# Decode temporaries carved out of the prompt's output accumulator slot, with the decode step moved in the block order and its partial sums packed by partition

A Trainium2 kernel in Tile, reviewed for correctness before it was run.

## The reference

~~~python
import math
import jax, jax.numpy as jnp
from jax import lax
import numpy as np
D_MODEL = 1024
BATCH = 1
SEQ = 2048
DEPTH = 1
DEC_BATCH = 8
DEC_SEQ = 4
PAST_LEN = 16384
PAGE_SIZE = 128
A_HEAD_DIM = 64
A_HEADS = D_MODEL // A_HEAD_DIM
A_WIDTH = A_HEADS * A_HEAD_DIM
A_DECAY_LORA = 64
A_ICL_LORA = 64
A_GN_EPS = 64e-5
B_HEADS = 4
B_QK_DIM = D_MODEL // 8
B_V_DIM = 2 * B_QK_DIM
B_QK_WIDTH = B_HEADS * B_QK_DIM
B_V_WIDTH = B_HEADS * B_V_DIM
RET_CHUNK = 128
ROPE_BASE = 10000.0
LN_EPS = 1e-5
SHIFT_WIDTH = 3 * A_WIDTH + A_DECAY_LORA + A_ICL_LORA
IN_SPLITS = (A_WIDTH, A_WIDTH, A_WIDTH, A_DECAY_LORA, A_ICL_LORA,
             A_WIDTH,
             B_QK_WIDTH, B_QK_WIDTH, B_V_WIDTH, B_V_WIDTH,
             D_MODEL, D_MODEL)
IN_WIDTH = sum(IN_SPLITS)
DEEPNORM_ALPHA = (2.0 * DEPTH) ** 0.25
DEEPNORM_BETA = (8.0 * DEPTH) ** -0.25
kernel_name = 'rwkv7_retention_gated_hybrid_step'
def _split(p, sizes):
    out, o = [], 0
    for s in sizes:
        out.append(p[..., o:o + s])
        o += s
    return out
def _norm(x, eps):
    xf = x.astype(jnp.float32)
    m = jnp.mean(xf, axis=-1, keepdims=True)
    v = jnp.mean(jnp.square(xf - m), axis=-1, keepdims=True)
    return ((xf - m) * lax.rsqrt(v + eps)).astype(x.dtype)
def _rotary(x, pos):
    half = x.shape[-1] // 2
    theta = 1.0 / (ROPE_BASE ** jnp.linspace(0.0, 1.0, half, dtype=jnp.float32))
    ang = pos[:, None] * theta[None, :]
    cos = jnp.cos(ang)[None, :, None, :].astype(x.dtype)
    sin = jnp.sin(ang)[None, :, None, :].astype(x.dtype)
    x1, x2 = x[..., :half], x[..., half:]
    return jnp.concatenate([x1 * cos - x2 * sin, x1 * sin + x2 * cos], axis=-1)
def _rwkv7_recurrence(s0, r, w, k, v, kk, a):
    def step(s, inp):
        r_t, w_t, k_t, v_t, kk_t, a_t = inp
        s_kk = jnp.einsum('nhvk,nhk->nhv', s, kk_t)
        s = (s * w_t[:, :, None, :] - s_kk[..., None] * (kk_t * a_t)[:, :, None, :]
             + v_t[..., None] * k_t[:, :, None, :])
        return s, jnp.einsum('nhvk,nhk->nhv', s, r_t)
    xs = tuple(jnp.swapaxes(t, 0, 1) for t in (r, w, k, v, kk, a))
    s, y = lax.scan(step, s0, xs)
    return s, jnp.swapaxes(y, 0, 1)
def _retention_chunk(s, q, k, v, log_gamma):
    L = q.shape[2]
    idx = jnp.arange(L, dtype=jnp.float32)
    diff = idx[:, None] - idx[None, :]
    decay = jnp.exp(jnp.maximum(diff, 0.0)[None] * log_gamma[:, None, None]) * (diff >= 0)[None]
    scores = jnp.einsum('nhid,nhjd->nhij', q, k) * decay[None]
    inner = jnp.einsum('nhij,nhje->nhie', scores, v)
    cross = jnp.einsum('nhid,nhde->nhie', q, s) * jnp.exp((idx[None, :] + 1.0) * log_gamma[:, None])[None, :, :, None]
    k_dec = k * jnp.exp((L - 1.0 - idx)[None, :] * log_gamma[:, None])[None, :, :, None]
    s_new = s * jnp.exp(L * log_gamma)[None, :, None, None] + jnp.einsum('nhjd,nhje->nhde', k_dec, v)
    return s_new, inner + cross
def _retention(s0, q, k, v):
    n, t = q.shape[0], q.shape[1]
    log_gamma = jnp.log1p(-jnp.exp2(-5.0 - jnp.arange(B_HEADS, dtype=jnp.float32)))
    L = RET_CHUNK if t % RET_CHUNK == 0 else t
    nc = t // L
    def blocks(z):
        return z.reshape(n, nc, L, B_HEADS, z.shape[-1]).transpose(1, 0, 3, 2, 4)
    def body(s, qkv):
        return _retention_chunk(s, qkv[0], qkv[1], qkv[2], log_gamma)
    s, o = lax.scan(body, s0, (blocks(q), blocks(k), blocks(v)))
    return s, o.transpose(1, 0, 3, 2, 4).reshape(n, t, B_HEADS, B_V_DIM)
def _layer(x, c, shift_prev, s_wkv, s_ret, pos0,
           w_ada, b_ada, w_in, mu_shift, w0, w_decay_up, a0, w_icl_up, k_k, k_a, r_k,
           gn_a_gain, gn_a_bias, w_out, ln_gain, ln_bias):
    n, t, _ = x.shape
    dt = x.dtype
    ada = jax.nn.silu(c) @ w_ada + b_ada
    shift_c, scale_c, gate_c = _split(ada, (D_MODEL, D_MODEL, D_MODEL))
    u = x * (1.0 + scale_c[:, None, :]) + shift_c[:, None, :]
    proj = u @ w_in
    p_sh = proj[..., :SHIFT_WIDTH]
    prev = jnp.concatenate([shift_prev[:, None, :].astype(dt), p_sh[:, :-1]], axis=1)
    p_mix = p_sh + (prev - p_sh) * mu_shift
    new_shift = p_sh[:, -1]
    r, k, v, wd, ad = _split(p_mix, IN_SPLITS[:5])
    z_a, q_b, k_b, v_b, z_b, g_a, g_b = _split(proj[..., SHIFT_WIDTH:], IN_SPLITS[5:])
    w_log = -jax.nn.softplus(-(w0 + jnp.tanh(wd) @ w_decay_up)) - 0.5
    decay = jnp.exp(-jnp.exp(w_log.astype(jnp.float32)))
    a = jax.nn.sigmoid(a0 + ad @ w_icl_up)
    hs = (n, t, A_HEADS, A_HEAD_DIM)
    kk = (k * k_k).reshape(hs).astype(jnp.float32)
    kk = kk / jnp.maximum(jnp.sqrt(jnp.sum(kk * kk, axis=-1, keepdims=True)), 1e-12)
    k_mod = k * (1.0 + (a - 1.0) * k_a)
    f32 = lambda z: z.reshape(hs).astype(jnp.float32)
    r_h, k_h, v_h, a_h = f32(r), f32(k_mod), f32(v), f32(a)
    s_wkv_new, y_a = _rwkv7_recurrence(s_wkv.astype(jnp.float32), r_h, decay.reshape(hs), k_h, v_h, kk, a_h)
    y_a = _norm(y_a, A_GN_EPS).reshape(n, t, A_WIDTH).astype(dt) * gn_a_gain + gn_a_bias
    bonus = (jnp.sum(r_h * k_h * r_k.astype(jnp.float32), axis=-1, keepdims=True) * v_h).reshape(n, t, A_WIDTH)
    o_a = (y_a + bonus.astype(dt)) * jax.nn.silu(z_a)
    pos = jnp.arange(t, dtype=jnp.float32) + pos0
    q_h = _rotary(q_b.reshape(n, t, B_HEADS, B_QK_DIM), pos).astype(jnp.float32)
    k_hb = _rotary(k_b.reshape(n, t, B_HEADS, B_QK_DIM), pos).astype(jnp.float32) * (B_QK_DIM ** -0.5)
    v_hb = v_b.reshape(n, t, B_HEADS, B_V_DIM).astype(jnp.float32)
    s_ret_new, y_b = _retention(s_ret.astype(jnp.float32), q_h, k_hb, v_hb)
    o_b = _norm(y_b, LN_EPS).reshape(n, t, B_V_WIDTH).astype(dt) * jax.nn.silu(z_b)
    merged = jax.nn.sigmoid(g_a) * o_a + jax.nn.sigmoid(g_b) * o_b
    sub = merged @ w_out
    y = _norm(DEEPNORM_ALPHA * x + gate_c[:, None, :] * sub, LN_EPS) * ln_gain + ln_bias
    return y, new_shift, s_wkv_new, s_ret_new
def setup_inputs(seed: int = 0) -> dict:
    key = jax.random.key(seed)
    ks = jax.random.split(key, 24)
    def nrm(k, shape, s):
        return jax.random.normal(k, shape, jnp.float32) * s
    col_scale = np.ones((IN_WIDTH,), np.float32)
    col_scale[2 * A_WIDTH:3 * A_WIDTH] = DEEPNORM_BETA
    vb0 = SHIFT_WIDTH + A_WIDTH + 2 * B_QK_WIDTH
    col_scale[vb0:vb0 + B_V_WIDTH] = DEEPNORM_BETA
    w0_base = jnp.tile(jnp.linspace(-6.5, -1.5, A_HEAD_DIM, dtype=jnp.float32), A_HEADS)
    return {
        'x_prompt': nrm(ks[0], (BATCH, SEQ, D_MODEL), 1.0),
        'x_sample': nrm(ks[1], (DEC_BATCH, DEC_SEQ, D_MODEL), 1.0),
        'c_prompt': nrm(ks[2], (BATCH, D_MODEL), 1.0),
        'c_sample': nrm(ks[3], (DEC_BATCH, D_MODEL), 1.0),
        'state_shift': nrm(ks[4], (DEPTH, DEC_BATCH, SHIFT_WIDTH), 1.0),
        'state_wkv': nrm(ks[5], (DEPTH, DEC_BATCH, A_HEADS, A_HEAD_DIM, A_HEAD_DIM), 1.0),
        'state_ret': nrm(ks[6], (DEPTH, DEC_BATCH, B_HEADS, B_QK_DIM, B_V_DIM), 0.3),
        'w_ada': nrm(ks[7], (DEPTH, D_MODEL, 3 * D_MODEL), 0.5 * D_MODEL ** -0.5),
        'b_ada': nrm(ks[8], (DEPTH, 3 * D_MODEL), 0.01),
        'w_in': nrm(ks[9], (DEPTH, D_MODEL, IN_WIDTH), D_MODEL ** -0.5) * jnp.asarray(col_scale),
        'mu_shift': jax.random.uniform(ks[10], (DEPTH, SHIFT_WIDTH), jnp.float32),
        'w0': w0_base[None, :] + nrm(ks[11], (DEPTH, A_WIDTH), 0.1),
        'w_decay_up': nrm(ks[12], (DEPTH, A_DECAY_LORA, A_WIDTH), 0.5 * A_DECAY_LORA ** -0.5),
        'a0': nrm(ks[13], (DEPTH, A_WIDTH), 0.1),
        'w_icl_up': nrm(ks[14], (DEPTH, A_ICL_LORA, A_WIDTH), A_ICL_LORA ** -0.5),
        'k_k': 0.85 + nrm(ks[15], (DEPTH, A_WIDTH), 0.02),
        'k_a': 1.0 + nrm(ks[16], (DEPTH, A_WIDTH), 0.02),
        'r_k': nrm(ks[17], (DEPTH, A_HEADS, A_HEAD_DIM), 0.1),
        'gn_a_gain': 1.0 + nrm(ks[18], (DEPTH, A_WIDTH), 0.02),
        'gn_a_bias': nrm(ks[19], (DEPTH, A_WIDTH), 0.01),
        'w_out': nrm(ks[20], (DEPTH, D_MODEL, D_MODEL), DEEPNORM_BETA * D_MODEL ** -0.5),
        'ln_gain': 1.0 + nrm(ks[21], (DEPTH, D_MODEL), 0.02),
        'ln_bias': nrm(ks[22], (DEPTH, D_MODEL), 0.01),
    }
def reference(x_prompt, x_sample, c_prompt, c_sample, state_shift, state_wkv, state_ret,
              w_ada, b_ada, w_in, mu_shift, w0, w_decay_up, a0, w_icl_up, k_k, k_a, r_k,
              gn_a_gain, gn_a_bias, w_out, ln_gain, ln_bias):
    h_p, h_s = x_prompt, x_sample
    sh_p, wkv_p, ret_p, sh_s, wkv_s, ret_s = [], [], [], [], [], []
    dt_p = x_prompt.dtype
    for l in range(DEPTH):
        params = (w_ada[l], b_ada[l], w_in[l], mu_shift[l], w0[l], w_decay_up[l], a0[l], w_icl_up[l],
                  k_k[l], k_a[l], r_k[l], gn_a_gain[l], gn_a_bias[l], w_out[l], ln_gain[l], ln_bias[l])
        zero_shift = jnp.zeros((BATCH, SHIFT_WIDTH), dt_p)
        zero_wkv = jnp.zeros((BATCH, A_HEADS, A_HEAD_DIM, A_HEAD_DIM), jnp.float32)
        zero_ret = jnp.zeros((BATCH, B_HEADS, B_QK_DIM, B_V_DIM), jnp.float32)
        h_p, s1, s2, s3 = _layer(h_p, c_prompt, zero_shift, zero_wkv, zero_ret, 0, *params)
        h_s, t1, t2, t3 = _layer(h_s, c_sample, state_shift[l], state_wkv[l], state_ret[l], PAST_LEN, *params)
        sh_p.append(s1.astype(dt_p))
        wkv_p.append(s2.astype(dt_p))
        ret_p.append(s3.astype(dt_p))
        sh_s.append(t1.astype(state_shift.dtype))
        wkv_s.append(t2.astype(state_wkv.dtype))
        ret_s.append(t3.astype(state_ret.dtype))
    return (h_p, h_s, jnp.stack(sh_p), jnp.stack(wkv_p), jnp.stack(ret_p),
            jnp.stack(sh_s), jnp.stack(wkv_s), jnp.stack(ret_s))
_drawn_inputs = setup_inputs
def setup_inputs(seed=0):
    import zlib
    import numpy as np
    out = dict(_drawn_inputs(seed))
    spreads = {}
    factors = {'r_k': 16.858,
     'gn_a_gain': 168.984,
     'gn_a_bias': 200.0,
     'ln_gain': 7.498,
     'ln_bias': 42.397}
    for name, (base, spread) in spreads.items():
        noise = np.random.default_rng([zlib.crc32(name.encode()), seed]).standard_normal(out[name].shape)
        drawn = base * np.exp(spread * noise) if base else spread * noise
        out[name] = __import__('jax').numpy.asarray(drawn.astype(out[name].dtype))
    for name, factor in factors.items():
        out[name] = (out[name] * factor).astype(out[name].dtype)
    return out
~~~

## The kernel before

This version passed the check below.

Parts that the change does not touch are left out, as marked.

~~~python
import heapq
import math
from contextlib import ExitStack, contextmanager
import numpy as np
import concourse.bass as bass
import concourse.tile as tile
from concourse import mybir
F32 = mybir.dt.float32
F32R = mybir.dt.float32r
F16 = mybir.dt.float16
I32 = mybir.dt.int32
AF = mybir.ActivationFunctionType
ALU = mybir.AluOpType
AX = mybir.AxisListType
PSUM = bass.MemoryType.PSUM
DRAM = bass.MemoryType.DRAM
MUL, ADD, SUB, MAX = ALU.mult, ALU.add, ALU.subtract, ALU.max
D = 1024
NK = D // 128
SEG = 512
JT = 256
C = JT // 64
HD = 64
NPAIR = 8
NH_B = 4
NDEC = 8
TDEC = 4
ND = NDEC * TDEC
PAST = 16384
SHW = 3200
NSB = SHW // 128
ALPHA = 2.0 ** 0.25
LN_EPS = 1e-5
GN_EPS = 64e-5
CDEC = math.exp(-0.5)
LN2 = math.log(2.0)
NWB, NFX, NT3, NT2, NT5 = 3, 4, 2, 10, 10
STAY = 0.5
WIN = 500
DWIN = 600
SWITCH = 200
AHEAD = 1000000
NOB = 1
BEGIN = "G0 A P0 J R P1 N O G1 S J M00 M01 M10"
ORDER = "P0 J R G0 D P1 N O G1 S J M00 M01 M10"
LAST = "P0 J N P1 J E R G0 G1 S O M00 M01 M10 M11"
INORD = 1
LATE = ()
EARLY = ()
EVICT = 0
NG = 3
DL = 2.55
FIRST = 24, 41, 57, 0, 8
HU = 0
WARM = 0
AH = (((0,0),(1,0)),((2,0),),((3,0),),((4,0),),((0,1),(1,1)),((2,1),),((3,1),),((4,1),))
RUN = 2
UPO = 700
DOFF = 0
JBN = 3, 2, 2, 2, 2
JB=dict(zip(("AR", "W", "UV", "BT", "Z"), JBN))
NPP,NSM = 3,3
VOFF = {}
# ... lines 64 to 67 left out
NVEC = _o
COFF = {}
_o = 0
for _n, _c in (("id", 128), ("ma", 128), ("scan", C * 65), ("rmask", 128),
               ("rcol", 4), ("kcol", 4), ("epsr", 4), ("md", 64), ("rmd", 128), ("kdd", 4), ("epsd", 4),
               ("sq", 8), ("sq32", 256)):
    COFF[_n] = _o
    _o += _c
NCST = _o
def _gammas():
    return np.log1p(-np.exp2(-5.0 - np.arange(NH_B, dtype=np.float32))).astype(np.float64)
def host_constants(seq):
# ... lines 80 to 88 left out
    put("ma", np.tile(np.concatenate([strict, incl], 1), (2, 1)))
# ... lines 90 to 95 left out
    levels = np.tile(np.concatenate(lev, 1), (2, 1)).astype(f)
# ... lines 97 to 101 left out
    put("scan", np.tile(sm.reshape(1, -1), (128, 1)))
# ... lines 103 to 113 left out
    put("md", np.tile(md, (4, 1)))
# ... lines 115 to 120 left out
    put("sq", np.tile(oh, (4, 1)))
    put("sq32", np.tile(oh.T.reshape(1, -1), (128, 1)))
# ... lines 123 to 135 left out
def host_layout(x_prompt, x_sample, c_prompt, c_sample, state_shift, state_wkv, state_ret, w_ada, b_ada, w_in,
                mu_shift, w0, w_decay_up, a0, w_icl_up, k_k, k_a, r_k, gn_a_gain, gn_a_bias, w_out, ln_gain, ln_bias):
    ac = np.ascontiguousarray
    A = np.asarray
# ... lines 140 to 195 left out
_PSTRIDE = 1 << 24
MARG = 0
_LAT = {"PE": {None: 0.20, "PE": -9.0}, "ACT": {None: 0.16, "PE": 0.25 + MARG, "ACT": 0.13}, "DVE": {None: 0.14, "PE": 0.25 + MARG},
        "POOL": {None: 0.08, "PE": 0.20 + MARG}}
_ZERO = np.zeros(1, np.int8)
class View:
    def __init__(self, tile_, v, ops, dt):
        self.t, self.v, self.ops, self.dt = tile_, v, ops, dt
    @property
# ... lines 205 to 231 left out
    def _terms(s):
# ... lines 233 to 243 left out
        return out
    def real(self):
        a = self.t.real
        for op in self.ops:
            a = op(a)
        return a
    def box(self):
# ... lines 251 to 254 left out
        p1, f1 = p0 + 1, f0 + 1
        for n, st in zip(self.v.shape, self.v.strides):
            if st >= _PSTRIDE:
                p1 += (n - 1) * (st // _PSTRIDE)
# ... lines 259 to 261 left out
    def elems(self):
        return int(np.prod(self.v.shape[1:]))
    def row(self):
        return (self.v.__array_interface__["data"][0] - self.t.base) // _PSTRIDE
class VTile:
    def __init__(self, tag, shape, dt, name, whole):
        self.tag, self.shape, self.dt, self.name, self.whole = tag, shape, dt, name, whole
        st, f = [], 1
# ... lines 270 to 273 left out
        self.base = v.__array_interface__["data"][0]
        self.real = None
        self.nops = 0
        self.first = self.last = None
        self.placed = False
        self.free_at = 0.0
        self.reads, self.writes = [], []
        self.view = View(self, v, (), dt)
class Tag:
    def __init__(self, pool, tag, bufs, psum):
        self.pool, self.tag, self.bufs, self.psum = pool, tag, bufs, psum
        self.order, self.next = [], 0
        self.free = [0.0] * bufs
        self.waiting = []
        self.live = set()
    def prepare(self):
        ends, self.conc = [], []
        for i, t in enumerate(self.order):
            t.idx = i
            while ends and ends[0] < t.first.num:
                heapq.heappop(ends)
            heapq.heappush(ends, t.last.num)
            self.conc.append(len(ends))
        self.need = max(self.conc)
        assert self.need <= self.bufs, (self.pool.name, self.tag, self.need)
        self.conc = np.array(self.conc)
    def fits(self, t):
# ... lines 301 to 304 left out
        if self.tag == "ww" and INORD:
            return False
        ahead = sorted([i for i in self.live if i > self.next] + [t.idx])
        j, n = self.next, len(ahead)
        for i in ahead:
            if i > j:
                if n + int(self.conc[j:i].max()) > self.bufs:
                    return False
                j = i
# ... lines 314 to 317 left out
    def place(self, t):
        self.live.add(t.idx)
        t.placed = True
        while self.next < len(self.order) and self.order[self.next].placed:
            self.next += 1
        return self.free.pop(0)
    def release(self, t):
        self.live.discard(t.idx)
        self.free.append(t.free_at)
        self.free.sort()
class VPool:
    def __init__(self, plan, name, bufs, space=None):
        self.plan, self.name, self.bufs, self.space = plan, name, bufs, space
        self.tags = {}
    def tile(self, shape, dt, tag=None, name=None, bufs=None):
        key = tag or name
        if key not in self.tags:
            self.tags[key] = Tag(self, key, bufs or self.bufs, self.space is PSUM)
        t = VTile(self.tags[key], list(shape), dt, name or key, self.space is PSUM)
        return t.view
class Op:
    __slots__ = ("bundle", "eng", "after", "fn", "succ", "npred", "ready", "new", "tiles", "prio", "sig", "num", "occ", "lat", "start", "name", "lab")
_OUTS = ("out", "out_")
_INS = ("in_", "in0", "in1", "lhsT", "rhs", "bias", "scale", "scalar", "scalar1", "scalar2", "identity", "data0", "data1")
class Eng:
    def __init__(self, plan, name):
        self.plan, self.name = plan, name
    def __getattr__(self, method):
        def call(*a, **kw):
            return self.plan.add(self.name, method, a, kw)
        return call
def _big(q):
    return q.shape == (128, 128) and q.dt == "float32r"
class Plan:
    def __init__(self, tc, ctx):
        self.tc, self.nc, self.ctx = tc, tc.nc, ctx
        self.ops, self.pools = [], []
# ... lines 355 to 361 left out
    def bundle(self):
# ... lines 363 to 366 left out
        self.open = None
    def pool(self, name, bufs, space=None):
        p = VPool(self, name, bufs, space)
        self.pools.append(p)
        return p
    def add(self, eng, method, a, kw):
        outs, ins = [], []
        for k, x in list(enumerate(a)) + list(kw.items()):
            if not isinstance(x, View):
                continue
            if (k == 0 and "out" not in kw) or k in _OUTS:
                outs.append(x)
            else:
                ins.append(x)
        op = Op()
        op.after = []
        op.bundle = ()
        op.eng, op.succ, op.npred, op.ready, op.new, op.tiles = eng, [], 0, 0.0, [], []
        op.num = len(self.ops)
        op.prio = op.num + self.prio_off
        if eng in ("DVE", "ACT", "POOL") and any(x.t.whole for x in ins):
            op.prio -= EVICT
        op.sig, op.occ, op.lat = self.cost(eng, method, a, kw, outs, ins)
        preds = {}
        for x in ins:
            b = x.box()
            for q, c in x.t.writes:
                if _meet(b, c):
                    preds[id(q)] = q
        for x in outs:
            b = x.box()
            for lst in (x.t.writes, x.t.reads):
                for q, c in lst:
                    if _meet(b, c):
                        preds[id(q)] = q
        for x in outs:
            b = x.box()
            t = x.t
            t.writes = [e for e in t.writes if not _covers(b, e[1])]
            t.reads = [e for e in t.reads if not _covers(b, e[1])]
            t.writes.append((op, b))
        for x in ins:
            x.t.reads.append((op, x.box()))
        for t in {id(x.t): x.t for x in outs + ins}.values():
            t.nops += 1
            t.last = op
            op.tiles.append(t)
            if t.first is None:
                t.first = op
                op.new.append(t)
                t.tag.order.append(t)
            elif id(t.first) not in preds:
                t.first.after.append(op)
                op.npred += 1
        if self.hold is not None:
            preds[id(self.hold)] = self.hold
        if eng == "SP" and self.queue is not None:
            if self.queue:
                self.queue[-1].after.append(op)
                op.npred += 1
            self.queue.append(op)
        for q in preds.values():
            if q is not op:
                q.succ.append(op)
                op.npred += 1
        if self.open is not None and eng == "PE":
            if self.open:
                head = self.open[0]
                for q in preds.values():
                    if q not in self.open and head not in q.succ:
                        q.succ.append(head)
                        head.npred += 1
                head.after.append(op)
                op.npred += 1
                for t in op.new:
                    t.first = head
                    head.new.append(t)
                op.new = []
            self.open.append(op)
# ... lines 446 to 460 left out
    def cost(self, eng, method, a, kw, outs, ins):
# ... lines 462 to 468 left out
        if eng == "PE":
            r = kw["lhsT"] if "lhsT" in kw else kw["in_"]
            K, M = r.v.shape[0], int(np.prod(r.v.shape[1:]))
# ... lines 472 to 503 left out
    def schedule(self):
# ... lines 505 to 531 left out
        while n < total:
# ... lines 533 to 615 left out
            for g in woken:
                if g.free and g.waiting:
                    w, g.waiting = sorted(g.waiting, key=lambda o: o.prio), []
                    for o in w:
                        offer(o)
# ... lines 621 to 625 left out
            for q in op.succ:
                q.npred -= 1
                q.ready = max(q.ready, end + op.lat.get(q.eng, op.lat[None]))
                if q.npred == 0:
                    offer(q)
        self.span = max(t_eng.values())
        return order
    def choose(self, av, pe, st):
        first = av[0][0]
# ... lines 635 to 639 left out
        if not c:
            c = [(x[0] + SWITCH * pe.lost(x[2].sig), i) for i, x in enumerate(av) if x[0] < first + WIN]
        return min(c)[1]
    def emit(self):
        order = self.schedule()
        real = {}
        for p in self.pools:
            kw = {} if p.space is None else {"space": p.space}
            real[id(p)] = self.ctx.enter_context(self.tc.tile_pool(name=p.name, bufs=p.bufs, **kw))
        with self.tc.manual_schedule():
            for op in order:
                for t in op.new:
                    g = t.tag
                    t.real = real[id(g.pool)].tile(t.shape, t.dt, tag=g.tag, name=t.name, bufs=g.bufs)
                r = op.fn()
                op.name = getattr(getattr(r, "ins", r), "name", None)
        self.order = order
def misfit(tiles):
    done, bad = [], None
    for t in tiles:
        g = t.tag
        if not g.fits(t):
            bad = g
            break
        done.append((g, t, g.next, g.free[0]))
        g.place(t)
# ... lines 666 to 675 left out
class PEOp:
    __slots__ = ("shape", "at", "dt", "passes", "stream", "load")
    def __init__(self, dt, K, M, n, r0, c0):
        part = lambda x: 128 if x > 64 else 64 if x > 32 else 32
        self.shape, self.at, self.dt = (part(K), part(M)), (r0, c0), dt
        self.passes = 2 if dt == "float32" else 1
# ... lines 682 to 690 left out
DRAIN = 0.097
class Array:
    def __init__(self):
        self.shape, self.free, self.start, self.last, self.used, self.passes = None, 0.0, 0.0, 0.0, [], 0
    def lost(self, q):
# ... lines 696 to 713 left out
    def _beside(self, q):
        rows, cols = (max(1, x // 32) for x in q.shape)
        for r, c in self.used:
            if rows == 4 and c == q.at[1] or cols == 4 and r == q.at[0] or (r, c) == q.at:
                return False
        return len(self.used) < (2 if max(q.shape) > 32 else 4)
class Mixer:
    def __init__(self, ctx, tc, i, o, seq, dseg):
# ... lines 722 to 726 left out
        self.dseg = dseg
        pool = pl.pool
        self.cp = pool("cp", 1)
        self.up = pool("up", 1)
        self.ww = pool("ww", NWB)
        self.t5p = pool("t5", NT5)
        self.fxp = pool("fx", NFX)
        self.t3p = pool("t3", NT3)
        self.t2p = pool("t2", NT2)
        self.jb = pool("jb", 2)
        self.j1 = pool("j1", 1)
        self.tn = pool("tn", 4)
        self.drp = pool("drp", 1, space=DRAM)
        self.cache = {}
        self.wfirst = {}
        self.pp = pool("pp", NPP, space=PSUM)
        self.sm = pool("sm", NSM, space=PSUM)
        self.ch = pool("ch", 1, space=PSUM)
        self.yy = pool("yy", 1, space=PSUM)
        self.mg = {}
        self.begin = None
        self.first, self.early, self.turn = {}, {}, []
        self.zf = []
        self.zd = {}
        self.lwop = None
        self.setup()
    def t5(self, shape=(128, 512), dt=F32):
        return self.t5p.tile(list(shape), dt, tag="t5", name="t5")
    def fx(self, shape=(128, 512), dt=F32):
        return self.fxp.tile(list(shape), dt, tag="fx", name="fx")
    def t3(self, shape=(128, JT), dt=F32):
        return self.t3p.tile(list(shape), dt, tag="t3", name="t3")
    def d3(self, shape=(128, JT), dt=F32):
        return self.t2p.tile(list(shape), dt, tag="t2", name="d3")
    def t2(self, shape=(128, JT), dt=F32):
        return self.t2p.tile(list(shape), dt, tag="t2", name="t2")
    def ps(self, shape=(128, 512)):
        return self.sm.tile(list(shape), F32, tag="sm", name="sm")
    def tiny(self, n=16, dt=F32):
        return self.tn.tile([128, n], dt, tag="tn%d%s" % (n, "i" if dt == I32 else ""), name="tn", bufs={72: 1, 48: 2, 8: 2, 128: 3}.get(n, 4))
    def act(self, out, in_, func, bias=0.0, scale=1.0):
        return self.A.activation(out, in_, func, bias=bias, scale=scale)
    def setup(self):
        cp, i, nc = self.cp, self.i, self.nc
        c1 = lambda shape, name, dt=F32: cp.tile(list(shape), dt, name=name)
        cT = c1((128, NK, 9), "cT")
        self.pl.queue = []
        nc.sync.dma_start(out=cT, in_=i["cT"])
        self.vec = c1((128, NVEC), "vec")
        self.cst = c1((128, NCST), "cst")
        self.sct = c1((128, NK, 32), "sct")
        self.G.memset(self.sct, 0.0)
        th = self.tiny(NK * 9).rearrange("p (k n) -> p k n", n=9)
        self.act(th, cT, AF.Tanh, scale=0.5)
        self.V.scalar_tensor_tensor(out=self.sct[:, :, 0:9], in0=th, scalar=1.0, in1=cT, op0=ADD, op1=MUL)
        self.V.tensor_scalar(out=self.sct[:, :, 0:9], in0=self.sct[:, :, 0:9], scalar1=0.5, scalar2=None, op0=MUL)
        self.ident = self.cc("id")
        self.ada = cp.tile([128, 16, 9], F32, name="ada")
        nc.sync.dma_start(out=self.vec, in_=i["vec"])
        ba = self.vv("ba")[:, 8:16]
        self.V.tensor_scalar(out=ba, in0=ba, scalar1=1.0, scalar2=None, op0=ADD)
        z = self.j1.tile([128, 4, D], F32, tag="zt", name="wa")
# ... lines 789 to 795 left out
    def setup2(self):
        self.vdram = self.drp.tile([ND, D], F32, name="vdram")
        self.gdram = self.drp.tile([9, D], F32, name="gdram")
        cp, i, nc = self.cp, self.i, self.nc
        c1 = lambda shape, name, dt=F32: cp.tile(list(shape), dt, name=name)
# ... lines 801 to 836 left out
        self.ddram = self.drp.tile([128, 65, ND], F32, name="ddram")
# ... lines 838 to 864 left out
    def ada_gate(self):
        nc = self.nc
        for c in range(2):
# ... lines 868 to 878 left out
            self.T.matmul(ps, lhsT=self.vv("sel"), rhs=a, start=True, stop=True)
            s = slice(c * 512, (c + 1) * 512)
            g = self.t5()
            nc.sync.dma_start(out=g[0:9], in_=self.i["bg"][:, s].broadcast_to([9, 512]))
            self.V.tensor_tensor(out=g[0:9], in0=ps, in1=g[0:9], op=ADD)
            nc.sync.dma_start(out=self.gdram[:, s], in_=g[0:9])
    def hilo(self, hi, lo, src, eng=None):
        self.A.copy(out=hi, in_=src)
        (eng or self.V).tensor_tensor(out=lo, in0=src, in1=hi.bitcast(F32), op=SUB)
    def uprep(self, s):
        nc = self.nc
        dec = s == self.dseg
        self.uh, self.ul = [], []
        if dec:
            xd = self.d3((128, NK, ND))
            self.pl.hold = self.lwop
            nc.sync.dma_start(out=xd, in_=self.i["xd"])
            self.pl.hold = None
            xv = xd.rearrange("p k (t n) -> p k t n", n=NDEC)
            for e, op in ((8, MUL), (0, ADD)):
                av = self.ada[:, e:e + 8, 1:9].unsqueeze(2).broadcast_to([128, NK, TDEC, NDEC])
                self.V.tensor_tensor(out=xv, in0=xv, in1=av, op=op)
        for k in range(NK):
            if s == 0:
                self.ada_block(k)
            new = self.t5 if s == 0 else self.fx
            x = new()
            nc.sync.dma_start(out=x, in_=self.i["xt"][s, k])
            if s == 0:
                for n, g in AH[k]:
                    self.ahead(n, g)
            u = new()
            self.act(u, x, AF.Identity, bias=self.ada[:, k, 0:1], scale=self.ada[:, 8 + k, 0:1])
            hi = self.up.tile([128, SEG + ND], F32R, tag="uh%d" % k, name="uh")
            lo = self.up.tile([128, SEG + ND], F32R, tag="ul%d" % k, name="ul")
            parts = [(u[:, 0:256], 0), (xd[:, k, :], 256), (u[:, 256:512], 256 + ND)] if dec else [(u, 0)]
            for src, c0 in parts:
                d = slice(c0, c0 + src.shape[1])
                self.V.tensor_copy(out=hi[:, d], in_=src)
                self.V.tensor_tensor(out=lo[:, d], in0=src, in1=hi[:, d].bitcast(F32), op=SUB)
# ... lines 919 to 926 left out
        self.rope = [self.cp.tile([128, 512], F32, tag="rope%d" % j, name="rope") for j in range(2)]
        for j in range(2):
            nc.sync.dma_start(out=self.rope[j], in_=self.i["rope"][s, j])
    def ahead(self, n, g):
        new = lambda tag: self.jb.tile([128, 512], F32R, tag=tag, name="w0", bufs=JB[tag])
        blk = FIRST[n]
        kw = {}
        if n == 2:
            t = self.jb.tile([128, 2, 512], F32R, tag="W", name="w0", bufs=JB["W"])
# ... lines 936 to 940 left out
        if not kw:
            if g == 0:
                self.wfirst[n] = self.ww.tile([128, 2, 2, 512], F32R, tag="ww", name="ww")
            kw = dict(hi=self.wfirst[n][:, g, 0], lo=self.wfirst[n][:, g, 1])
        self.first[blk, g] = self.split(self.i["wf"][blk, g], **kw)
        if g == 0 and n > 2:
            self.early[blk] = (self.ch, self.yy)[n - 3].tile([128, 512], F32, tag=("ch", "yy")[n - 3], name="pp")
# ... lines 948 to 958 left out
    def wpair(self, name, ix, srcs, keep=True, to=None):
        key = (name,) + ix
        w = self.ww.tile([128, 2, 2, 512], F32R, tag="ww", name="ww")
# ... lines 962 to 965 left out
        else:
            for g, src in enumerate(srcs):
                self.split(src, w[:, g, 0], w[:, g, 1])
            if keep:
                self.cache[key] = self.drp.tile([128, 2, 2, 512], F32, name="wc_" + "_".join(map(str, key)))
                self.nc.sync.dma_start(out=self.cache[key], in_=w.bitcast(F32))
        return [(w[:, g, 0], w[:, g, 1]) for g in range(2)]
    def proj(self, s, blk, dst, to=None):
        dec = s == self.dseg
        n = 2 if dec else 1
        pts = [self.early.pop(blk, None) or self.pp.tile([128, 512], F32, tag="pp", name="pp") for _ in range(n)]
# ... lines 977 to 1017 left out
    def lora_seg(self, s):
# ... lines 1019 to 1021 left out
        for w in range(2):
            L = self.j1.tile([128, 512], F32R, tag="lora%d" % w, name="lora")
# ... lines 1024 to 1027 left out
    def lora_weights(self, p):
# ... lines 1029 to 1032 left out
        w = self.jb.tile([128, 4, 128], F32R, tag="lw", name="lw")
# ... lines 1034 to 1036 left out
    def lora_up(self, ps, w, which, cols):
        x = self.lora[which]
        self.T.matmul(ps, lhsT=w[:, which], rhs=x[:, cols], start=True, stop=False)
        self.T.matmul(ps, lhsT=w[:, 2 + which], rhs=x[:, cols], start=False, stop=True)
    def silu_gate(self, s, zb, gb, dz, dg, out):
        for (p, c0, n) in self.proj(s, zb, dz, out):
            t = self.t5()
# ... lines 1044 to 1050 left out
    def rstd(self, var, eps, n, P=128):
        V = self.V
# ... lines 1053 to 1064 left out
    def pair_inputs(self, s, p):
# ... lines 1066 to 1077 left out
        g = self.jb.tile([128, 512], F32, tag="gate", name="gate_t", bufs=NG)
        self.silu_gate(s, 25 + p, 49 + p, 25 + p, 49 + p, g)
        return r, k, v, sq, g, lw
    def prep(self, s, p, j, slot, r, k, v, kn, g, lw):
        V, A, G, T = self.V, self.A, self.G, self.T
# ... lines 1083 to 1101 left out
        P = self.t2((128, C, 65))
        self.act(P, cu, AF.Exp, scale=-0.5 * CDEC)
        PL = self.jb.tile([128, C], F32, tag="PL", name="PL")
# ... lines 1105 to 1107 left out
        AR = self.jb.tile([128, C, 128], F32, tag="AR", name="AR", bufs=JB["AR"])
        BK = self.j1.tile([128, C, 128], F32, tag="BK", name="BK")
# ... lines 1110 to 1116 left out
        for h in range(2):
            R = slice(h * 64, h * 64 + 64)
# ... lines 1119 to 1126 left out
        bv = self.jb.tile([128, JT], F32, tag="bv", name="bv")
        V.tensor_tensor(out=bv, in0=ps[:, 0:JT], in1=v2, op=MUL)
        UV = self.jb.tile([128, C, 2, 64], F32, tag="UV", name="UV", bufs=JB["UV"])
# ... lines 1130 to 1140 left out
        BT = self.jb.tile([128, C, 128], F32, tag="BT", name="BT", bufs=JB["BT"])
        A.copy(out=BT, in_=ps)
        W = self.jb.tile([128, 2, C, 128], F32, tag="W", name="W", bufs=JB["W"])
        ma = self.cc("ma").unsqueeze(1).broadcast_to([128, C, 128])
        HS = (slice(0, 64), slice(64, 128))
# ... lines 1146 to 1151 left out
        for h in range(2):
            R = HS[h]
# ... lines 1154 to 1158 left out
    def half(self, s, p, j, ins):
        if not self.turns:
            self.B16 = self.j1.tile([128, 2 * C, 64], F16, tag="B16", name="B16")
        self.prep(s, p, j, len(self.turns), *ins)
    def solve(self):
        V, A, G, T = self.V, self.A, self.G, self.T
        HS = (slice(0, 64), slice(64, 128))
        ps_, self.turns = self.turns, []
        Q = range(len(ps_))
        N = len(Q) * C
# ... lines 1169 to 1172 left out
        ZX = self.j1.tile([128, 2, 2 * C, 64], F16, tag="ZX", name="ZX")[:, :, 0:N]
        H = self.j1.tile([128, 2 * C, 64], F16, tag="HH", name="HH")[:, 0:N]
        lv = lambda l: self.lev[:, l].unsqueeze(1).broadcast_to([128, N, 64])
        pn = lambda: self.ps().rearrange("p (c t) -> p c t", c=2 * C)[:, 0:N]
        def blocks(name, x):
# ... lines 1178 to 1180 left out
            return t
        def prod(ps, lhs, rhs):
            with self.pl.bundle():
                for c in range(N):
                    T.matmul(ps[:, c], lhsT=lhs[:, c], rhs=self.id16 if rhs is None else rhs[:, c], start=True, stop=True)
        V.tensor_tensor(out=ZX[:, 0], in0=M16, in1=lv(0), op=MUL)
        ZB = blocks("Z", ZX[:, 0])
# ... lines 1188 to 1192 left out
        for l in range(1, 6):
# ... lines 1194 to 1200 left out
            if l < 5:
                ZB = self.bd["Z"][:, 0:N]
# ... lines 1203 to 1213 left out
        Z = self.j1.tile([128, 2 * C, 64], F32, tag="Z", name="Z")[:, 0:N]
        V.tensor_tensor(out=Z, in0=ps, in1=ZX[:, 0], op=ADD)
        Y = self.yy.tile([128, 512], F32, tag="yy", name="yy").rearrange("p (c t) -> p c t", c=2 * C)
# ... lines 1217 to 1219 left out
        for c in range(C):
            cp = self.ch.tile([128, 512], F32, tag="ch", name="ch").rearrange("p (k q t) -> p k q t", k=4, q=2)
            X, U, S = (cp[:, i, 0:len(Q)] for i in range(3))
# ... lines 1223 to 1230 left out
            for q in Q:
                p, AR, W, UV, BT, PL = ps_[q][:6]
                for h in range(2):
                    R = HS[h]
# ... lines 1235 to 1243 left out
            for q in Q:
                UV = ps_[q][3]
# ... lines 1246 to 1256 left out
            for q in Q:
                p, AR, W, UV, BT, PL = ps_[q][:6]
                if c < C - 1:
                    for h in range(2):
                        R = HS[h]
# ... lines 1262 to 1267 left out
        po = self.yy.tile([128, 512], F32, tag="yy", name="po").rearrange("p (q e t) -> p q e t", q=2, e=2)
# ... lines 1269 to 1281 left out
    def merge(self, p, j, g):
        cs = slice(j * JT, (j + 1) * JT)
        A, G, t = self.A, self.G, g[:, cs]
        self.V.tensor_tensor(out=t, in0=t, in1=self.ob[p % 2][:, cs], op=ADD)
        mh, ml = self.mtile(p % 2)
        self.A.copy(out=mh[:, cs], in_=t)
        G.tensor_tensor(out=ml[:, cs], in0=t, in1=mh[:, cs].bitcast(F32), op=SUB)
    def decode(self):
        V, A, G, T, nc = self.V, self.A, self.G, self.T, self.nc
        HS = (slice(0, 64), slice(64, 128))
        b8 = lambda a, n=ND: a.unsqueeze(2).broadcast_to([128, a.shape[1], n])
        vb = lambda name: b8(self.vv(name))
        p8 = lambda a: a.rearrange("p (b t) -> p b t", b=8)
        d8 = lambda: self.d3((128, 8, ND))
        def load(b, n):
            t = self.d3((128, n, ND))
            nc.sync.dma_start(out=t, in_=self.ddram[:, b:b + n])
            return t
        def mixed(b0, nb):
            bs = slice(b0, b0 + nb)
            cur = load(b0, nb)
            nc.sync.dma_start(out=self.o["nss"][:, bs], in_=cur[:, :, ND - NDEC:ND])
            m = self.d3((128, nb, ND))
            self.pl.hold = self.lwop
            nc.sync.dma_start(out=m[:, :, 0:NDEC], in_=self.i["ssh"][:, bs])
            self.pl.hold = None
            V.tensor_tensor(out=m[:, :, NDEC:ND], in0=cur[:, :, 0:ND - NDEC], in1=cur[:, :, NDEC:ND], op=SUB)
            V.tensor_tensor(out=m[:, :, 0:NDEC], in0=m[:, :, 0:NDEC], in1=cur[:, :, 0:NDEC], op=SUB)
            V.tensor_tensor(out=m, in0=m, in1=b8(self.vv("mu")[:, bs]), op=MUL)
            V.tensor_tensor(out=m, in0=m, in1=cur, op=ADD)
            return m
        lo = mixed(24, 1)[:, 0]
        turn = self.pl.ops[-1]
        A.activation(lo[0:64], lo[0:64], AF.Tanh)
        pl = [p8(self.ps()[:, 0:256]) for _ in range(2)]
        for p2 in range(NPAIR // 2):
            lw = self.d3((128, 2, 128))
            self.pl.hold = turn
            for q in range(2):
                nc.sync.dma_start(out=lw[:, q], in_=self.i["wl"][2 * p2 + q, :, 2])
            self.pl.hold = None
            for w in range(2):
                for q in range(2):
                    T.matmul(pl[w][:, 2 * p2 + q], lhsT=lw[HS[w], q], rhs=lo[HS[w]], start=True, stop=True)
# ... lines 1326 to 1330 left out
        for t in range(1, TDEC):
            c = slice(t * NDEC, (t + 1) * NDEC)
            V.tensor_tensor(out=P[:, :, c], in0=P[:, :, (t - 1) * NDEC:t * NDEC], in1=P[:, :, c], op=ADD)
        Pi = d8()
# ... lines 1335 to 1340 left out
        self.act(sq, kn, AF.Square)
        ps = p8(self.ps()[:, 0:256])
        T.matmul(ps, lhsT=self.bones.bitcast(F32), rhs=sq, start=True, stop=True)
        V.tensor_scalar(out=sq, in0=ps, scalar1=1e-24, scalar2=None, op0=MAX)
# ... lines 1345 to 1347 left out
        AR = self.jb.tile([128, 8, 64], F32, tag="AR", name="AR", bufs=JB["AR"])
        BK = self.j1.tile([128, 8, 64], F32, tag="BK", name="BK")
# ... lines 1350 to 1364 left out
        bv = self.jb.tile([128, 8, ND], F32, tag="bv", name="bv")
# ... lines 1366 to 1370 left out
        W = self.jb.tile([128, 2, 8, 64], F32, tag="W", name="W", bufs=JB["W"])
# ... lines 1372 to 1375 left out
        BT = self.jb.tile([128, 8, 64], F32, tag="BT", name="BT", bufs=JB["BT"])
# ... lines 1377 to 1379 left out
        UV = self.jb.tile([128, 8, 64], F32, tag="UV", name="UV", bufs=JB["UV"])
# ... lines 1381 to 1389 left out
        big = lambda: self.pp.tile([128, 512], F32, tag="pp", name="pp")
# ... lines 1391 to 1470 left out
        for h in range(NH_B):
# ... lines 1472 to 1481 left out
            for n2 in range(4):
                ke = self.d3((128, 2, 128))
                V.tensor_tensor(out=ke[0:ND], in0=kd.unsqueeze(1).broadcast_to([ND, 2, 128]),
                                in1=self.cc("sq")[0:ND, n2 * 2:n2 * 2 + 2].unsqueeze(2).broadcast_to([ND, 2, 128]),
# ... lines 1486 to 1500 left out
            rs = self.rstd(mv[:, 1:2], self.cc("epsd")[0:ND, h:h + 1], 1, ND)
            yn = self.d3()
            V.tensor_scalar(out=yn[0:ND], in0=py, scalar1=mv[:, 0:1], scalar2=rs, op0=SUB, op1=MUL)
            ps = self.ps()
            for e in range(2):
                T.transpose(out=ps[:, e * ND:(e + 1) * ND], in_=yn[0:ND, e * 128:(e + 1) * 128],
                            identity=self.ident[0:ND, 0:ND])
            ob = outb[:, 2 * h:2 * h + 2]
            V.tensor_tensor(out=ob, in0=ps[:, 0:2 * ND].rearrange("p (e t) -> p e t", e=2), in1=ob, op=MUL)
        V.tensor_tensor(out=outa, in0=outa, in1=outb, op=ADD)
        mh, ml = self.d3((128, 8, ND), F32R), self.d3((128, 8, ND), F32R)
        self.hilo(mh, ml, outa)
        self.md = (mh, ml)
    def mtile(self, b):
        if self.mg.get(b) is None:
            self.mg[b] = (self.up.tile([128, 512], F32R, tag="mh%d" % b, name="mh"),
                          self.up.tile([128, 512], F32R, tag="ml%d" % b, name="ml"))
        return self.mg[b]
    def groupnorm(self, Y3, n):
        V = self.V
# ... lines 1521 to 1530 left out
    def rotary(self, parts, out):
        V = self.V
        co, si = self.rope
        for p, c0, n in parts:
            cs = slice(c0, c0 + n)
            t = self.t5()
            V.tensor_tensor(out=out[:, cs], in0=p, in1=co[:, cs], op=MUL)
# ... lines 1538 to 1540 left out
    def ret_proj(self, s, h):
        V, A, G, T = self.V, self.A, self.G, self.T
# ... lines 1543 to 1548 left out
        vt = self.j1.tile([128, 4, 256], F32, tag="vt", name="vt")
        pv = [self.pp.tile([128, 2, 256], F32, tag="pp", name="pp") for _ in range(2)]
# ... lines 1551 to 1573 left out
    def ret_gate(self, s, h, e):
        g = self.jb.tile([128, 512], F32, tag="ob%d" % e, name="ob", bufs=NOB)
        self.silu_gate(s, 41 + 2 * h + e, 57 + 2 * h + e, 41 + 2 * h + e, 57 + 2 * h + e, g)
        self.ob[e] = g
    def ret_math(self, s, h):
        V, A, G, T = self.V, self.A, self.G, self.T
# ... lines 1580 to 1634 left out
    def outproj(self, s, h, dec):
        T, V, A, G = self.T, self.V, self.A, self.G
# ... lines 1637 to 1639 left out
        if h == 0:
            self.zt = self.j1.tile([128, 4, D], F32, tag="zt", name="zt")
        for q in range(4):
            qs = slice(q * 256, (q + 1) * 256)
            if last:
                if q % 2 == 0:
                    wg = self.ww.tile([128, 2, 2, 512], F32R, tag="ww", name="ww")
# ... lines 1647 to 1652 left out
            for i2 in range(2):
                pz = self.pp.tile([128, 2, 256], F32, tag="pp", name="pp")
# ... lines 1655 to 1679 left out
    def outproj_last(self, s):
# ... lines 1681 to 1685 left out
        gain, bias = ([self.up.tile([128, SEG + ND], F32, tag="u%s%d" % (c, 4 + r), name="row")[:, 0:512] for c in "hl"]
# ... lines 1687 to 1691 left out
        for q in range(4):
            t = [self.up.tile([128, SEG + ND], F32R, tag="u%s%d" % (c, q), name="wo")[:, 0:512] for c in "hl"]
            w.append(self.split(self.i["wo"][h, q], *t, gate=q))
        for i in range(4):
            if i % 2 == 0:
                st, mv = self.tiny(48), self.tiny(8)
            for f in range(2):
                pz = self.pp.tile([128, 2, 256], F32, tag="pp", name="pp")
                for j in range(2):
                    hi, lo = w[2 * f + j]
                    n = 0
                    for k in (1, 0):
                        mh, ml = self.mg[k]
                        for a, m in ((hi, mh), (hi, ml), (lo, mh)):
                            T.matmul(pz[:, j], lhsT=m[:, i * 128:(i + 1) * 128], rhs=a[:, ws[k]], start=n == 0, stop=n == 5)
                            n += 1
                z = self.zt[:, i, hs[f]]
                V.tensor_tensor(out=z, in0=pz.rearrange("p a b -> p (a b)"), in1=z, op=ADD)
                x = i % 2 * 12 + f * 6
# ... lines 1711 to 1713 left out
            if x == 0:
                continue
            rs = self.rstd(mv[:, 1:4:2], LN_EPS, 2)
            nb = self.tiny(4)[:, 0:2]
            V.scalar_tensor_tensor(out=nb, in0=mv[:, 0:4:2], scalar=-1.0, in1=rs, op0=MUL, op1=MUL)
            for x in range(2):
                for f in range(2):
                    z = self.zt[:, i - 1 + x, hs[f]]
                    if f == 0 or i == 3:
                        V.scalar_tensor_tensor(out=z, in0=z, scalar=mv[:, 2 * x:2 * x + 1], in1=gain[f], op0=SUB, op1=MUL)
                        V.scalar_tensor_tensor(out=z, in0=z, scalar=rs[:, x:x + 1], in1=bias[f], op0=MUL, op1=ADD)
                    else:
                        self.act(z, z, AF.Identity, bias=nb[:, x:x + 1], scale=rs[:, x:x + 1])
                        G.tensor_tensor(out=z, in0=z, in1=gain[f], op=MUL)
                        G.tensor_tensor(out=z, in0=z, in1=bias[f], op=ADD)
                    nc.sync.dma_start(out=self.o["yp"][rows[i - 1 + x], hs[f]], in_=z)
    def outproj_dec(self, h, w):
        T, V, A = self.T, self.V, self.A
        ws = [slice(k * 256, (k + 1) * 256) for k in range(2)]
        for q, (hi, lo) in w:
            if h == 0:
                self.zd[q] = self.d3()
            if h == NH_B - 1 and q % 2 == 0:
                self.zf.append(self.fx())
            pd = self.ps()[0:ND, 0:256]
            n = 0
            for k in range(2):
                for a, m in ((hi, 0), (hi, 1), (lo, 0)):
                    T.matmul(pd, lhsT=self.md[m][:, 2 * h + k, :], rhs=a[:, ws[k]], start=n == 0, stop=n == 5)
                    n += 1
            z = self.zd[q][0:ND]
            if h == 0:
                A.copy(out=z, in_=pd)
            else:
                o = z if h < NH_B - 1 else self.zf[-1][0:ND, q % 2 * 256:q % 2 * 256 + 256]
                V.tensor_tensor(out=o, in0=pd, in1=z, op=ADD)
            if h == NH_B - 1 and q == 3:
                self.final([[z[0:ND] for z in self.zf]], ND, [self.i["xs"]], [self.o["ys"]], True)
    def final(self, zs, P, xin, xo, dec):
        V, G, nc = self.V, self.G, self.nc
        n = len(zs)
        st = self.tiny(48)[0:P]
        mv = self.tiny(8)[0:P]
        hs = [slice(q * 512, (q + 1) * 512) for q in range(2)]
        for q in range(2):
            gate = self.fx()
# ... lines 1760 to 1785 left out
    def run(self):
# ... lines 1787 to 1839 left out
        self.pl.emit()
def build(tc, ins, outs, seq, dseg):
    with ExitStack() as ctx:
        Mixer(ctx, tc, ins, outs, seq, dseg).run()
def kernel(**inputs):
# ... lines 1845 to 1849 left out
    ins = {n: nc.dram_tensor("in_" + n, a.shape, mybir.dt.from_np(a.dtype), kind="ExternalInput").ap()
           for n, a in lay.items()}
    outs = {n: nc.dram_tensor("out_" + n, sh, F32, kind="ExternalOutput").ap() for n, sh in out_shapes(seq)}
# ... lines 1853 to 1857 left out
~~~

## The change

The decode branch used to draw its small tiles from the `t2` tag that the prompt's recurrence needs. The change borrows the 16 KiB `zt` slot between two segments' output projections and divides it into sixteen 256-column slots, handed out by the plan when an op first uses a tile. `D` moves behind `O` so that the previous accumulator is finished before the borrowing starts. The two decode low-rank products share one PSUM bank, and the four decode output sums become four 32-partition bands of one tile, leaving more `t2` and `sm` slots for the prompt.

~~~diff
--- before.py
+++ after.py
@@ -41,9 +41,9 @@
 SWITCH = 200
 AHEAD = 1000000
 NOB = 1
 BEGIN = "G0 A P0 J R P1 N O G1 S J M00 M01 M10"
-ORDER = "P0 J R G0 D P1 N O G1 S J M00 M01 M10"
+ORDER = "P0 J R G0 P1 N O D G1 S J M00 M01 M10"
 LAST = "P0 J N P1 J E R G0 G1 S O M00 M01 M10 M11"
 INORD = 1
 LATE = ()
 EARLY = ()
@@ -281,8 +281,10 @@
         self.view = View(self, v, (), dt)
 class Tag:
     def __init__(self, pool, tag, bufs, psum):
         self.pool, self.tag, self.bufs, self.psum = pool, tag, bufs, psum
+        self.host = pool.host
+        self.slots, self.size = list(range(bufs)), pool.size
         self.order, self.next = [], 0
         self.free = [0.0] * bufs
         self.waiting = []
         self.live = set()
@@ -325,10 +327,10 @@
         self.live.discard(t.idx)
         self.free.append(t.free_at)
         self.free.sort()
 class VPool:
-    def __init__(self, plan, name, bufs, space=None):
-        self.plan, self.name, self.bufs, self.space = plan, name, bufs, space
+    def __init__(self, plan, name, bufs, space=None, host=None, size=0):
+        self.plan, self.name, self.bufs, self.space, self.host, self.size = plan, name, bufs, space, host, size
         self.tags = {}
     def tile(self, shape, dt, tag=None, name=None, bufs=None):
         key = tag or name
         if key not in self.tags:
@@ -406,9 +408,11 @@
             t.reads = [e for e in t.reads if not _covers(b, e[1])]
             t.writes.append((op, b))
         for x in ins:
             x.t.reads.append((op, x.box()))
-        for t in {id(x.t): x.t for x in outs + ins}.values():
+        used = {id(x.t): x.t for x in outs + ins}
+        used.update({id(t.tag.host): t.tag.host for t in used.values() if t.tag.host is not None})
+        for t in used.values():
             t.nops += 1
             t.last = op
             op.tiles.append(t)
             if t.first is None:
@@ -645,15 +649,34 @@
         real = {}
         for p in self.pools:
             kw = {} if p.space is None else {"space": p.space}
             real[id(p)] = self.ctx.enter_context(self.tc.tile_pool(name=p.name, bufs=p.bufs, **kw))
+        left = {}
+        for op in order:
+            for t in op.tiles:
+                if t.tag.host is not None:
+                    left[id(t)] = left.get(id(t), 0) + 1
         with self.tc.manual_schedule():
             for op in order:
-                for t in op.new:
+                for t in sorted(op.new, key=lambda t: t.tag.host is not None):
                     g = t.tag
+                    if g.host is not None:
+                        t.slot = g.slots.pop(0)
+                        a = g.host.real[:, t.slot * g.size:(t.slot + 1) * g.size].bitcast(t.dt)
+                        a = a[0:t.shape[0], 0:int(np.prod(t.shape[1:]))]
+                        n = "abc"[:len(t.shape) - 1]
+                        if len(n) > 1:
+                            a = a.rearrange("p (%s) -> p %s" % (" ".join(n), " ".join(n)), **dict(zip(n, t.shape[1:])))
+                        t.real = a
+                        continue
                     t.real = real[id(g.pool)].tile(t.shape, t.dt, tag=g.tag, name=t.name, bufs=g.bufs)
                 r = op.fn()
                 op.name = getattr(getattr(r, "ins", r), "name", None)
+                for t in op.tiles:
+                    if t.tag.host is not None:
+                        left[id(t)] -= 1
+                        if left[id(t)] == 0:
+                            t.tag.slots.append(t.slot)
         self.order = order
 def misfit(tiles):
     done, bad = [], None
     for t in tiles:
@@ -746,9 +769,8 @@
         self.mg = {}
         self.begin = None
         self.first, self.early, self.turn = {}, {}, []
         self.zf = []
-        self.zd = {}
         self.lwop = None
         self.setup()
     def t5(self, shape=(128, 512), dt=F32):
         return self.t5p.tile(list(shape), dt, tag="t5", name="t5")
@@ -756,9 +778,9 @@
         return self.fxp.tile(list(shape), dt, tag="fx", name="fx")
     def t3(self, shape=(128, JT), dt=F32):
         return self.t3p.tile(list(shape), dt, tag="t3", name="t3")
     def d3(self, shape=(128, JT), dt=F32):
-        return self.t2p.tile(list(shape), dt, tag="t2", name="d3")
+        return self.dz.tile(list(shape), dt, tag="dz", name="d3")
     def t2(self, shape=(128, JT), dt=F32):
         return self.t2p.tile(list(shape), dt, tag="t2", name="t2")
     def ps(self, shape=(128, 512)):
         return self.sm.tile(list(shape), F32, tag="sm", name="sm")
@@ -889,9 +911,9 @@
         nc = self.nc
         dec = s == self.dseg
         self.uh, self.ul = [], []
         if dec:
-            xd = self.d3((128, NK, ND))
+            xd = self.t2((128, NK, ND))
             self.pl.hold = self.lwop
             nc.sync.dma_start(out=xd, in_=self.i["xd"])
             self.pl.hold = None
             xv = xd.rearrange("p k (t n) -> p k t n", n=NDEC)
@@ -1287,8 +1309,10 @@
         self.A.copy(out=mh[:, cs], in_=t)
         G.tensor_tensor(out=ml[:, cs], in0=t, in1=mh[:, cs].bitcast(F32), op=SUB)
     def decode(self):
         V, A, G, T, nc = self.V, self.A, self.G, self.T, self.nc
+        z = self.j1.tile([128, 4 * D], F32, tag="zt", name="dz").t
+        self.dz = VPool(self.pl, "dz", 4 * D // JT, host=z, size=JT)
         HS = (slice(0, 64), slice(64, 128))
         b8 = lambda a, n=ND: a.unsqueeze(2).broadcast_to([128, a.shape[1], n])
         vb = lambda name: b8(self.vv(name))
         p8 = lambda a: a.rearrange("p (b t) -> p b t", b=8)
@@ -1312,9 +1336,10 @@
             return m
         lo = mixed(24, 1)[:, 0]
         turn = self.pl.ops[-1]
         A.activation(lo[0:64], lo[0:64], AF.Tanh)
-        pl = [p8(self.ps()[:, 0:256]) for _ in range(2)]
+        ps = self.ps()
+        pl = [p8(ps[:, w * 256:(w + 1) * 256]) for w in range(2)]
         for p2 in range(NPAIR // 2):
             lw = self.d3((128, 2, 128))
             self.pl.hold = turn
             for q in range(2):
@@ -1507,9 +1532,9 @@
                             identity=self.ident[0:ND, 0:ND])
             ob = outb[:, 2 * h:2 * h + 2]
             V.tensor_tensor(out=ob, in0=ps[:, 0:2 * ND].rearrange("p (e t) -> p e t", e=2), in1=ob, op=MUL)
         V.tensor_tensor(out=outa, in0=outa, in1=outb, op=ADD)
-        mh, ml = self.d3((128, 8, ND), F32R), self.d3((128, 8, ND), F32R)
+        mh, ml = self.t2((128, 8, ND), F32R), self.t2((128, 8, ND), F32R)
         self.hilo(mh, ml, outa)
         self.md = (mh, ml)
     def mtile(self, b):
         if self.mg.get(b) is None:
@@ -1730,19 +1755,20 @@
     def outproj_dec(self, h, w):
         T, V, A = self.T, self.V, self.A
         ws = [slice(k * 256, (k + 1) * 256) for k in range(2)]
         for q, (hi, lo) in w:
-            if h == 0:
-                self.zd[q] = self.d3()
+            if h == q == 0:
+                self.zd = self.t2()
             if h == NH_B - 1 and q % 2 == 0:
                 self.zf.append(self.fx())
+            R = slice(q * ND, (q + 1) * ND)
             pd = self.ps()[0:ND, 0:256]
             n = 0
             for k in range(2):
                 for a, m in ((hi, 0), (hi, 1), (lo, 0)):
                     T.matmul(pd, lhsT=self.md[m][:, 2 * h + k, :], rhs=a[:, ws[k]], start=n == 0, stop=n == 5)
                     n += 1
-            z = self.zd[q][0:ND]
+            z = self.zd[R]
             if h == 0:
                 A.copy(out=z, in_=pd)
             else:
                 o = z if h < NH_B - 1 else self.zf[-1][0:ND, q % 2 * 256:q % 2 * 256 + 256]
~~~

## The check

The check is the build for the chip, then a run in the instruction-level simulator with its race detector on. The run must end, and the outputs must be finite and agree with the reference within bounds. The ways it can end:

A. it passes
B. a data race: two accesses to the same memory (SBUF, PSUM or DRAM) that nothing orders, a PSUM bank conflict among them
C. a semaphore race: a wait that different increments can meet, or an increment or clear that is not ordered with a wait and can change what the wait sees
D. deadlock or hang: instructions wait on each other for ever, whether the build finds the cycle, the simulator stops, or the run times out
E. NaN or inf turns up in an output or on the way
F. wrong values: finite, but they differ from the reference by more than the check allows
G. a read of memory that was never written or still holds another tile's data, or an access out of bounds
H. the build refuses the kernel: no space, an operand or instruction that the hardware rules do not allow, or a check of the builder such as low-precision accumulation
I. the chip stops the program with an error

## The review, before the run

**Borrowed slot against the real accumulator.** `zt` lives in `j1` with one buffer, used by `wa`, each segment's `self.zt`, and now the host named `dz`. Every op on a sub-tile also carries the host, through `used.update({id(t.tag.host): ...})`. The host's `nops` and `last` therefore span all of decode, and the slot is not released early. `D` directly follows `O`. If decode runs in the first block after `dseg`, that `O` closes the old accumulator and the next `O` opens the new one. `run` is elided, but an overlap would trip `assert self.need <= self.bufs`. The real host is one Tile tile, so Tile orders its reuse against the accumulators on both sides.

**Sub-slots.** 4·1024/256 gives 16 slots. `place` and `release` follow the same op order in which `emit` pops and returns `slots`, and `left` counts the same `op.tiles`, so the list should not run dry. When a slot returns, earlier DMA or engine work may still be in flight. All slots are slices of one real tile, so Tile sees the overlapping bytes and adds the waits. Sorting `op.new` creates the host before its slices.

**Shapes.** Visible `d3` requests are at most 8·32 = 2·128 = 256 elements, exactly one slot. The rearrange splits a contiguous run, and a bitcast among 4-byte types keeps the size. Partial tiles such as `yn[0:ND]` are read only where written.

**Lifetimes beyond decode.** `mh`, `ml`, `zd` and the earlier `xd` now use `t2`, so nothing visible keeps the host alive past decode or asks for `self.dz` before it exists. Persistent `t2` use falls from six tiles to three.

**Plan bookkeeping, the place that deserves the least trust.** `dz` is built by `VPool(...)` directly, so it is not in `self.pools`. That rightly stops `emit` from opening a pool for it. But `fits` needs `idx` and `conc`, set in `prepare`, and the loop that calls `prepare` is elided. If it walked `self.pools`, the build would stop. Moving `D` past `P1` also keeps that pair's inputs live across decode, and the `t5` need must still be at most 10. Neither can be closed from the lines shown.

**Shared PSUM bank.** `pl[0]` and `pl[1]` are now columns 0–255 and 256–511 of one bank. Each product is a single matmul with `start=True, stop=True`, so clearing written-bits loses no partial sum. However, `HS[0]` and `HS[1]` are row groups 0–63 and 64–127, both writing all quadrants. The Trainium skill, “PSUM — Partial Sum Buffer”, says different row tiles writing one bank and quadrant at once can collide on silicon. The two old tiles avoided that. The writes are disjoint and on one engine in program order, so an ordinary race detector should accept them, but this is a real hardware doubt. Readers on different engines would be serialised by Tile's bank tracking.

**Partition bands.** `R` starts at 0, 32, 64 or 96 with 32 rows. The copy goes from PSUM rows 0–31 into a band. The add reads `pd` from PSUM and only `z` from SBUF. The Trainium skill, “VectorE: DVE Perf Modes”, restricts start partitions among SBUF inputs, so one SBUF input at another quadrant is legal. Each band is written at `h == 0` before it is read, and the last add returns to rows 0–31 of `zf`. `h == q == 0` creates `zd` once, provided that `q` begins at 0.

**Order and deadlock.** `hold` points at already recorded ops, so no dependency runs backwards. Emission follows one total order, and the borrowed slot is requested only after its predecessor's last op. `self.md` is needed first by `outproj_dec(0, ...)`, one block after `D`. Semaphores remain Tile's.

**Numerics.** Products, hi/lo splits and the order of summation are unchanged.

Chances: A 64%, B 11%, C 1%, D 4%, E 2%, F 3%, G 4%, H 10%, I 1%.

Forecast: A.

## The result

The version failed with a data race.

~~~text
PsumBankConflict: PSUM bank conflict (core 0): PE WRITE(sm_21367) and the earlier PE WRITE(sm_21367) both use PSUM bank 4, partitions 0-31, and nothing orders them: the earlier instruction is PE instruction #14490 and engine PE is only synchronized with PE instructions through #14458. PSUM collision: two Tensor Engine matmuls from different row tiles (stationary operands at SBUF partitions 0 and 64, tiling mode 64x128) write the same PSUM bank quadrant (partitions 0-127 and 0-127) without ordering. The PE array runs different row tiles of one tiling mode concurrently; on trn2 this is NRT error 1004 (PSUM_COLLISION) at 4 or more fp32 columns per matmul and silently wrong sums at 1-2 columns. Order the two with a semaphore wait, or put them on different banks. (neuron-cc's scheduler fences such pairs, in a pass concourse does not run; Tile serializes the accesses to each PSUM bank.)
Prior Instruction I-21370 :  PE Matmult wait:S[DMAHW2_49]>=960 out=[dt.float32@sm_21367_set+32:[[512, 128], [1, 32]]] in=[dt.float32@dz_21265_set+256:[[4096, 64], [1, 32]], dt.float32@dz_21265_set+2432:[[4096, 64], [1, 128]]] start_tensor_calc=True stop_tensor_calc=True tile_size=(64, 128) tile_position=(0, 0) 
Current Instruction I-21372 :  PE Matmult out=[dt.float32@sm_21367_set+256:[[512, 128], [1, 32]]] in=[dt.float32@dz_21265_set+262400:[[4096, 64], [1, 32]], dt.float32@dz_21265_set+264448:[[4096, 64], [1, 128]]] start_tensor_calc=True stop_tensor_calc=True tile_size=(64, 128) tile_position=(64, 0) 
~~~

## The repair

A later version passed the same check. Against the failing version:

~~~diff
--- before.py
+++ after.py
@@ -1331,20 +1331,19 @@
             self.pl.hold = None
             V.tensor_tensor(out=m[:, :, NDEC:ND], in0=cur[:, :, 0:ND - NDEC], in1=cur[:, :, NDEC:ND], op=SUB)
             V.tensor_tensor(out=m[:, :, 0:NDEC], in0=m[:, :, 0:NDEC], in1=cur[:, :, 0:NDEC], op=SUB)
             V.tensor_tensor(out=m, in0=m, in1=b8(self.vv("mu")[:, bs]), op=MUL)
             V.tensor_tensor(out=m, in0=m, in1=cur, op=ADD)
             return m
         lo = mixed(24, 1)[:, 0]
         turn = self.pl.ops[-1]
         A.activation(lo[0:64], lo[0:64], AF.Tanh)
-        ps = self.ps()
-        pl = [p8(ps[:, w * 256:(w + 1) * 256]) for w in range(2)]
+        pl = [p8(x[:, 0:256]) for x in (self.ps(), self.pp.tile([128, 512], F32, tag="pp", name="pp"))]
         for p2 in range(NPAIR // 2):
             lw = self.d3((128, 2, 128))
             self.pl.hold = turn
             for q in range(2):
                 nc.sync.dma_start(out=lw[:, q], in_=self.i["wl"][2 * p2 + q, :, 2])
             self.pl.hold = None
             for w in range(2):
                 for q in range(2):
                     T.matmul(pl[w][:, 2 * p2 + q], lhsT=lw[HS[w], q], rhs=lo[HS[w]], start=True, stop=True)
~~~

## Why

The fault is in the low-rank products at the start of `decode`. The change replaced two PSUM tiles by one: `ps = self.ps()` followed by `pl = [p8(ps[:, w * 256:(w + 1) * 256]) for w in range(2)]`. `ps()` is `[128, 512]` fp32, exactly one 2 KiB bank, so both products now write the same bank.

The matmul is `T.matmul(pl[w][:, 2 * p2 + q], lhsT=lw[HS[w], q], rhs=lo[HS[w]], start=True, stop=True)`. `HS` is `(slice(0, 64), slice(64, 128))`. With `w == 0` the stationary operand starts at partition 0, and with `w == 1` at partition 64. These are two row tiles of one 64x128 tiling mode, and both write output partitions 0-127, that is, all four quadrants.

The message's offsets locate the pair.

- **Prior instruction.** It writes `sm_21367_set+32`, which is column block 1 of 32 columns in the lower half: `w == 0`, `2 * p2 + q == 1`, so `p2 == 0`, `q == 1`. Its stationary offset 2432 is 9·256 + 128, the second half of a 256-column slot, which agrees with `q == 1`.
- **Current instruction.** It writes `sm_21367_set+256`, the first block of `pl[1]`: `w == 1`, `p2 == 0`, `q == 0`. Its stationary offset 264448 is 64·4096 + 2304, the same slot at partition 64, first half.

So the collision is in the first trip of `p2`, where `w` goes from 0 to 1. The current instruction prints no wait. The last PE instruction with which PE is synchronised is #14458, before #14490. The columns do not overlap, but the conflict is by bank and quadrant. Issue order on one engine is not enough either, because the array runs different row tiles concurrently.

In the version before, `[p8(self.ps()[:, 0:256]) for _ in range(2)]` took a separate `sm` tile for each `w`. Each bank then saw one row tile only during this loop.

The repair restores that separation: `pl = [p8(x[:, 0:256]) for x in (self.ps(), self.pp.tile([128, 512], F32, tag="pp", name="pp"))]`. `w == 0` writes a bank of `sm` and `w == 1` a bank of `pp`. This removes the shared bank, so it cures the cause and does not merely silence the check. It still takes one `sm` slot rather than two, and borrows one of the three `pp` slots instead.

Only that line changes in the repair shown. The borrowed `zt` slot, its slices, the new place of `D` in `ORDER`, the 32-partition bands in `outproj_dec` and the moves to `t2` all remain in the version that passed, so none of them by itself causes this failure.

In code order `w` alternates four times from 0 to 1 and three times back over the four trips of `p2`. Only the first conflict is reported, and whether the others would be reported is not run.

The tool says Tile serializes accesses to a bank, yet no wait stood between these two. The text shown does not settle why. Keeping one bank and adding a semaphore wait between the two row tiles is the message's other remedy; it is not run.

## On a chip

Yes, it can do harm. The Trainium skill's page “PSUM — Partial Sum Buffer” reports that two TensorE writes from different row tiles of one tiling mode into one bank and quadrant raise error 1004 on trn2 at four or more fp32 columns per matmul, and these write 32. Whether this pair overlaps in time on every run is not shown.

## The review in hindsight

The review found the cause and then chose another letter. It worked out that `HS[0]` and `HS[1]` are different row groups, "both writing all quadrants", in one bank, and that "The two old tiles avoided that".

The step that went wrong is "The writes are disjoint and on one engine in program order, so an ordinary race detector should accept them". It assumed without support that the detector judges by overlapping bytes and trusts order on one engine. The page it had just cited states the hazard by bank and quadrant, for two writes of the same engine. The check's own wording counts a PSUM bank conflict as a data race.

The code showed the rest: `for w in range(2)` inside each `p2` trip puts the two row tiles next to each other, and no instruction of another engine separates them in that inner loop. This place deserved the least trust. The review gave that to the elided loop that calls `prepare` and to the `t5` count, neither of which the lines shown could settle, and both turned out fine under the check. Its findings on the borrowed slot, the sub-slots and the partition bands agree with the later pass.

## What to carry to other kernels

When PSUM tiles are merged to save banks, list for each matmul into the merged bank the start partition of its stationary operand. Matmuls of one tiling mode whose stationary operands start at different partitions, such as K of 64 at partitions 0 and 64, are different row tiles. They may not write one bank and quadrant without a real ordering, even at disjoint columns and in program order on one engine. Give each row tile its own bank; here, taking the second bank from another pool passed the check.
